# A change to a kernel

A Trainium2 kernel in raw Bass. Each change is traced through the code before it is run; then its result is given, and at the end why.

## The inputs

From the reference program:

~~~python
D_MODEL = 1024
BATCH = 1
SEQ = 256
DEPTH = 1
D_MIX = D_MODEL
CONV_WIDTH = D_MIX // 2
CONV_GROUPS = 8
CONV_K = 3
DN_WIDTH = D_MIX - CONV_WIDTH
DN_HEADS = 4
DN_HEAD_DIM = DN_WIDTH // DN_HEADS
DN_CONV_K = 4
DN_CHUNK = 64
IN_COLS = 3 * CONV_WIDTH + 4 * DN_WIDTH + 2 * DN_HEADS
MEM_LEN = 256
X_HEADS = 4
X_HEAD_DIM = D_MODEL // X_HEADS
PEER_HEADS = 8
PEER_KEYS = 128
PEER_EXPERTS = PEER_KEYS * PEER_KEYS
PEER_TOPK = 16
PEER_QDIM = 128
PEER_HALF = PEER_QDIM // 2
PEER_BLOCK = 128
EPS = 1e-6
DEPTH_2 = 2
GRID_W = 64
CTX_LEN = 256
N_MIXERS = 4
MIX_CONV = 0
MIX_POOL = 1
MIX_MLA = 2
MIX_CHUNK = 3
BRANCH = D_MODEL
CONV_WIDTH_2 = 31
POOL_WINDOWS = (2, 4, 8, 16)
POOL_GROUP = BRANCH // len(POOL_WINDOWS)
MLA_HEADS = D_MODEL // 128
MLA_NOPE = 128
MLA_ROPE = 64
MLA_V = 128
MLA_Q_RANK = 3 * D_MODEL // 8
MLA_KV_RANK = D_MODEL // 4
MLA_KVC = MLA_KV_RANK + MLA_ROPE
MLA_SCALE = (MLA_NOPE + MLA_ROPE) ** -0.5
ROPE_THETA = 10000.0
Q_BLOCK = 128
CHUNK = 128
def setup_inputs(seed=0):
    out = dict(first_inputs(seed))
    for name, value in second_inputs(seed + 1).items():
        if name != "x":
            out[name + "_2"] = value
    return out
def setup_inputs(seed=0):
    import zlib
    import numpy as np
    out = dict(_drawn_inputs(seed))
    spreads = {}
    factors = {'dn_norm': 5.277,
     'norm_x': 8.0,
     'norm_mem': 8.0,
     'norm_ffn': 15.006,
     'norm_final': 2.884,
     'norm_g_2': 3.661,
     'b_mod_2': 6.945,
     'cv_db_2': 8.0,
     'cv_ln_g_2': 7.356,
     'cv_ln_b_2': 33.805,
     'pl_scale_2': 6.447}
    for name, (base, spread) in spreads.items():
        noise = np.random.default_rng([zlib.crc32(name.encode()), seed]).standard_normal(out[name].shape)
        drawn = base * np.exp(spread * noise) if base else spread * noise
        out[name] = jnp.asarray(drawn.astype(out[name].dtype))
    for name, factor in factors.items():
        out[name] = (out[name] * factor).astype(out[name].dtype)
    return out
~~~

## The kernel

This version passes the check below. Parts that the changes do not touch are left out, as marked.

~~~python
from contextlib import ExitStack
import concourse.bass as bass
from concourse import mybir
F32 = mybir.dt.float32
U32 = mybir.dt.uint32
ALU = mybir.AluOpType
ACT = mybir.ActivationFunctionType
AX_X = mybir.AxisListType.X
P = 128
D = 1024
S = 256
KB = D // P
TT = S // P
# ... lines 14 to 21 left out
for _name, _w in (("norm_mix", 8), ("norm_x", 8), ("norm_mem", 8), ("norm_ffn", 8), ("norm_final", 8),
                  ("norm_g0", 8), ("norm_g1", 8), ("conv_w", TAPS * 4), ("dn_conv_w", DN_TAPS * 12),
                  ("dn_norm", 1), ("cv_dw", CV_TAPS * 8), ("cv_db", 8), ("ln_g", 8), ("ln_b", 8),
# ... lines 25 to 30 left out
for _name, _w in (("ones", P), ("eps", 1), ("one", 1), ("iota16", 16), ("ident", P), ("upto", P), ("whole", P),
# ... lines 32 to 37 left out
UNITS = (["q", "k", "v", "b", "c", "h", "z"] + ["mem_k0", "mem_k1", "mem_v0", "mem_v1"]
         + ["mix_out0", "mix_out1", "xq0", "xq1", "xo0", "xo1", "pq0", "pq1"]
         + [f"cv_ab{i}" for i in range(4)] + ["cv_g0", "cv_g1", "cv_out0", "cv_out1"]
         + ["pl_v0", "pl_v1", "pl_g0", "pl_g1", "grp", "pl_out0", "pl_out1"])
CHAIN_UNITS = [["q", "k", "v", "b", "c", "h", "z", "mem_k0", "mem_k1", "mem_v0", "mix_out0", "mix_out1", "xq0", "xq1", "mem_v1",
                "xo0", "xo1", "pq0", "pq1"],
               ["q", "k", "v", "b", "c", "h", "z", "mix_out0", "mix_out1", "xq0", "xq1", "xo0", "xo1", "pq0", "pq1"]]
LAST_UNITS = UNITS[UNITS.index("cv_ab0"):]
LOADS = [(t, u) for t in range(TT) for u in CHAIN_UNITS[t]] + [(2, u) for u in LAST_UNITS]
W_SLOTS = 3
PQ1_SLOT = 3
LOAD_SLOT = ([i % 3 for i in range(len(CHAIN_UNITS[0]) - 1)] + [PQ1_SLOT] + [1 - i % 2 for i in range(len(CHAIN_UNITS[1]))]
             + [i % 3 for i in range(len(LAST_UNITS))])
LOAD_NO = {tu: i for i, tu in enumerate(LOADS)}
LOAD_COUNT = [LOAD_SLOT[:i + 1].count(LOAD_SLOT[i]) for i in range(len(LOADS))]
PAIR_BANKS = 2
# ... lines 54 to 60 stand in the diff
    FIRST_LAST[_u] = _n
    _n += LAST_PAIRS[_u]
FILL_FROM = 9
FILLS = [{}, {}]
for _i, _n in enumerate([f"{u}{g}" for u in ("c", "h", "z") for g in range(4)]
                        + [f"{u}{h}{g}" for u in ("mem_k0", "mem_k1", "mem_v0") for h in "ab" for g in range(4)]):
    FILLS[0].setdefault(FILL_FROM + _i // 2, []).append((_n[:-1], int(_n[-1])))
for _i, _n in enumerate([f"mem_v1{h}{g}" for h in "ab" for g in range(4)]):
    FILLS[0].setdefault(35 + _i // 2, []).append((_n[:-1], int(_n[-1])))
for _i, _n in enumerate([f"{u}{g}" for u in ("c", "h", "z") for g in range(4)]):
    FILLS[1].setdefault(FILL_FROM - 1 + _i, []).append((_n[:-1], int(_n[-1])))
FILLED = [{s + 1: [u for u, g in f if g == 3] for s, f in FILLS[t].items()} for t in range(TT)]
# ... lines 73 to 77 left out
TILE_BANKS = 3
CHAIN_TILES = (["ss_q", "ss_k", "gcum", "gB", "ktok", "vtok", "KK", "QK", "NT"]
               + ["P2", "PT2", "TT2", "P4", "PT4", "TT4", "P8", "TT8", "Y32", "T16", "T32", "TT32", "Y64", "TT64"]
               + ["intraT", "u", "wT"])
TILES = []
for _t in range(TT):
    TILES += ["ss_x.0", "logits.0", "ss_mem.0", "ss_x.1"] if _t == 0 else ["logits.1"]
    TILES += [f"{n}.{_t}" for n in CHAIN_TILES]
    for _c in (2 * _t, 2 * _t + 1):
# ... lines 87 to 93 stand in the diff
ROUNDS = 2 * GROUPS
GATHERS = ROUNDS * TOPK
RING = 8
BATCH = 2
SLOTS = GATHERS // BATCH
PER_GROUP = 2 * TOPK // BATCH
PER_TILE = SLOTS // TT
AUX = ["rep0.0", "rep0.1"]
for _q in range(GROUPS):
# ... lines 103 to 119 left out
H3_PARTS = (slice(0, P), slice(P, S - G), slice(S - G, S))
EARLY = 2
def build(nc, x_t, mem_t, cols_d, c_d, const_d, small_d, keys_d, units_d, grp_d, mod_d, uv_d, out_d, dbg=None):
    with ExitStack() as ctx:
        def sb(name, shape, dt=F32):
            return ctx.enter_context(nc.sbuf_tensor(name, shape, dt))
        sems = {}
        def sem(name):
            if name not in sems:
                sems[name] = ctx.enter_context(nc.semaphore(name))
            return sems[name]
        hA = sb("hA", [P, KB, S])
        xn = sb("xn", [P, KB, S])
        rinv = sb("rinv", [P, 1, S])
        wring = sb("wring", [P, W_SLOTS, KB, 512])
# ... lines 135 to 137 left out
        modc = sb("modc", [P, 48])
        gmod = sb("gmod", [P, 2, KB])
# ... lines 140 to 149 left out
        ps = ctx.enter_context(nc.psum_tensor("ps", [P, 8, 512], F32))
        def col(name, i=0, n=1):
            return cols[:, COLS[name][0] + i:COLS[name][0] + i + n]
        def cst(name):
            return const[:, CONST[name][0]:CONST[name][0] + CONST[name][1]]
        ident, ones = cst("ident"), cst("ones")
        def area(first, n):
            return arena[:, first:first + n]
        def blocks(ap, b):
            return ap.rearrange("p (b t) -> p b t", b=b)
# ... lines 160 to 166 left out
        def tokens(t):
            return slice(t * P, (t + 1) * P)
# ... lines 169 to 182 left out
        pq = blocks(area(R + 4096, 1024), KB)
        keys = blocks(area(R + 5120, 1024), PH)
        M = R + 13 * 512
        qkv = blocks(area(M, 1536), 12)
        sq = blocks(area(M, 1024), KB)
        zT, oT = blocks(area(M, 512), 4), blocks(area(M + 1024, 512), 4)
        qkv_pad = area(M + 1536, 12 * 131).rearrange("p (b t) -> p b t", b=12)
        yT = blocks(area(M + 1536, 1024), KB)
        hc_pad = area(M + 2560, 4 * 130).rearrange("p (b t) -> p b t", b=4)
        M2 = M + 1536 + 12 * 131
        bT = blocks(area(M2, 512), 4)
        S_st = blocks(area(M2 + 512, 512), NH)
        norm2 = area(M2 + 1024, 1024)
        cT, o_norm = blocks(norm2[:, 0:512], 4), norm2[:, 512:1024]
# ... lines 197 to 199 left out
        M3 = M2 + 2048
        mem_kT = blocks(area(M3, 2048), KB)
# ... lines 202 to 221 left out
        hB = blocks(area(12288, 2048), KB)
        ypad = area(0, 8 * 286).rearrange("p (b t) -> p b t", b=KB)
        sgb = blocks(area(2304, 512), 2)
        odd_taps = area(2816, S)
        tap_diag = [area(a, CV_TAPS * P).rearrange("p (a c) -> p a c", a=CV_TAPS) for a in (M4, 14336)]
        yc, gT, ycn = (blocks(area(5120 + 2048 * i, 2048), KB) for i in range(3))
        vpad = area(14336, 8 * 272).rearrange("p (b t) -> p b t", b=KB)
        win = [area(16512 + 544 * i, 544).rearrange("p (b t) -> p b t", b=2) for i in range(4)]
# ... lines 230 to 235 stand in the diff
            counts[name] = counts.get(name, 0) + 1
            ins.then_inc(sem(name), 1)
            return counts[name]
        def signal(eng, name, n=1):
            counts[name] = counts.get(name, 0) + n
            eng.sem_inc(sem(name), n)
        def did(eng, ins, name):
            n = post(ins, name)
            eng.wait_ge(sem(name), n)
            return n
        def need(eng, name, n=1):
            eng.wait_ge(sem(name), n)
        def tile_bank(name):
            return 4 + TILE_NO[name] % TILE_BANKS
        def tile_ps(name):
            return ps[:, tile_bank(name), :]
        def tile_heads(name):
            return blocks(tile_ps(name), NH)
        def tile_ready(eng, name):
            eng.wait_ge(sem("tiles"), TILE_NO[name] + 1)
        def tile_used(ins, name):
            ins.then_inc(sem(f"tile_free{tile_bank(name)}"), 1)
        def tile_used_wait(eng, ins, name):
            tile_used(ins, name)
            eng.wait_ge(sem(f"tile_free{tile_bank(name)}"), TILE_NO[name] // TILE_BANKS + 1)
        def pair_ps(t, name):
            return ps[:, PAIR_NO[t, name] % PAIR_BANKS, :]
        def pair_ready(eng, t, name):
            eng.wait_ge(sem("pairs"), PAIR_NO[t, name] + 1)
        def pair_used_wait(eng, ins, t, name):
            n = PAIR_NO[t, name]
            ins.then_inc(sem(f"pair_free{n % PAIR_BANKS}"), 1)
            eng.wait_ge(sem(f"pair_free{n % PAIR_BANKS}"), n // PAIR_BANKS + 1)
        def last_ps(p):
            return ps[:, p % LAST_BANKS, :]
        def last_ready(eng, p):
            eng.wait_ge(sem("last_pairs"), p + 1)
        def last_used_wait(eng, ins, p):
            ins.then_inc(sem(f"last_free{p % LAST_BANKS}"), 1)
            eng.wait_ge(sem(f"last_free{p % LAST_BANKS}"), p // LAST_BANKS + 1)
        aux_ps = ps[:, 2, :]
        def aux_ready(eng, name):
            eng.wait_ge(sem("aux"), AUX_NO[name] + 1)
        def aux_used_wait(eng, ins, name):
            ins.then_inc(sem("aux_free"), 1)
            eng.wait_ge(sem("aux_free"), AUX_NO[name] + 1)
        def acc_ps(q):
            return ps[:, 7 if q % 2 else 3, 0:256]
        block = ctx.enter_context(nc.Block())
        @block.sync
        def _(sp):
            sp.dma_start(hA[:, :, tokens(0)], x_t[:, :, tokens(0)]).then_inc(sem("x_in0"), 16)
            sp.dma_start(cols[:], cols_d).then_inc(sem("cols_in"), 16)
            for n, (t, u) in enumerate(LOADS):
# ... lines 290 to 293 left out
                if (t, u) == (2, "cv_ab2"):
                    sp.wait_ge(sem("chain_done"), TT)
                    sp.wait_ge(sem("row_free6"), GATHERS // RING)
                    sp.wait_ge(sem("row_free7"), GATHERS // RING)
                elif before and before[-1][0] == 2:
                    sp.wait_ge(sem("last_pairs"), FIRST_LAST[before[-1][1]] + LAST_PAIRS[before[-1][1]])
                elif slot == PQ1_SLOT:
                    sp.wait_ge(sem("pairs"), PAIR_NO[t, "xo1"] + 1)
                elif before:
                    b, v = before[-1]
                    sp.wait_ge(sem("pairs"), PAIR_NO[b, v + "b" if v.startswith("mem") else v] + 1)
                if u == "cv_g0":
                    sp.dma_start(count_inv, const_d[:, NCONST_KEPT:]).then_inc(sem("count_in"), 16)
                if u == "grp":
                    sp.dma_start(wring[:, slot, 0:4, :].rearrange("p k n -> p (k n)"), grp_d).then_inc(sem(f"w_in{slot}"), 16)
                else:
                    a = UNITS.index(u)
                    sp.dma_start(weights(t, u).rearrange("p k n -> p (k n)"),
                                 units_d[a if a < UNITS.index("grp") else a - 1]).then_inc(sem(f"w_in{slot}"), 16)
                if n == 0:
                    sp.dma_start(mem_n, mem_t).then_inc(sem("mem_in"), 16)
                if n == 2:
                    sp.dma_start(hA[:, :, tokens(1)], x_t[:, :, tokens(1)]).then_inc(sem("x_in1"), 16)
            for i in range(4):
                need(sp, "result", 2 * (i + 1))
                sp.dma_start(out_d[:, 2 * i:2 * i + 2], hB[:, 2 * i:2 * i + 2]).then_inc(sem("stored"), 16)
# ... lines 320 to 336 left out
        def _(pe):
            def tile_begin(name):
                n = TILE_NO[name]
                if n >= TILE_BANKS:
                    pe.wait_ge(sem(f"tile_free{tile_bank(name)}"), n // TILE_BANKS)
                return tile_ps(name)
            def sum_channels(name, src, width, ready=None):
                out = tile_begin(name)
                for k in range(KB):
                    if ready:
                        ready(k)
                    mm = pe.matmul(out[:, 0:width], lhsT=ones, rhs=src[:, k, :], start=(k == 0), stop=(k == KB - 1))
                post(mm, "tiles")
            def pair_begin(t, name, first_half):
                n = PAIR_NO[t, name]
                if first_half:
                    load = LOAD_NO[t, name.rstrip("ab") if name.startswith("mem") else name]
                    pe.wait_ge(sem(f"w_in{LOAD_SLOT[load]}"), 16 * LOAD_COUNT[load])
# ... lines 355 to 372 left out
            def quarter(t, name, g):
# ... lines 374 to 376 left out
                half = "ab".index(name[-1]) if memory else 0
# ... lines 378 to 402 left out
                post(mm, "tiles")
# ... lines 404 to 474 left out
                post(mm, "tiles")
# ... lines 476 to 483 left out
                        post(pe.matmul(out, lhsT=ones, rhs=norm2[:, 512 * i:512 * (i + 1)], start=True, stop=True), "tiles")
# ... lines 485 to 559 left out
                        post(mm, "tiles")
# ... lines 561 to 569 left out
                    post(mm, "tiles")
# ... lines 571 to 574 left out
                        post(mm, "tiles")
# ... lines 576 to 578 left out
                post(pe.matmul(out, lhsT=ones, rhs=o_norm, start=True, stop=True), "tiles")
# ... lines 580 to 601 left out
                    post(mm, "tiles")
# ... lines 603 to 609 left out
                    post(mm, "tiles")
# ... lines 611 to 622 left out
                    post(mm, "tiles")
# ... lines 624 to 640 left out
                        post(mm, "tiles")
# ... lines 642 to 670 left out
            post(pe.matmul(aux_ps[:, 0:2 * G], lhsT=ones, rhs=last_sums.rearrange("p i n -> p (i n)"), start=True, stop=True), "aux")
            def first_half():
                load = LOAD_NO[2, "cv_ab0"]
                w = wring[:, LOAD_SLOT[load]]
                pe.wait_ge(sem(f"w_in{LOAD_SLOT[load]}"), 16 * LOAD_COUNT[load])
                p = FIRST_LAST["cv_ab0"]
                out = last_ps(p)
                for t in range(TT):
# ... lines 679 to 681 left out
                    for j in range(2):
                        for k in range(KB):
                            mm = pe.matmul(out[:, j * S + t * P:j * S + (t + 1) * P], lhsT=w[:, k, j * P:(j + 1) * P],
                                           rhs=xn[:, k, tokens(t)], start=(k == 0), stop=(k == KB - 1))
                post(mm, "last_pairs")
            def last_half(u, i, rhs, ready=None, between=None):
                load = LOAD_NO[2, u]
                w = wring[:, LOAD_SLOT[load]]
                p = FIRST_LAST[u] + i
                if i == 0:
                    pe.wait_ge(sem(f"w_in{LOAD_SLOT[load]}"), 16 * LOAD_COUNT[load])
                if p >= LAST_BANKS:
                    pe.wait_ge(sem(f"last_free{p % LAST_BANKS}"), p // LAST_BANKS)
                out = last_ps(p)
                for j in range(2):
                    if j and between:
                        between()
                    for k in range(KB):
                        if ready and i == 0 and j == 0:
                            ready(k)
                        mm = pe.matmul(out[:, j * S:(j + 1) * S], lhsT=w[:, k, (2 * i + j) * P:(2 * i + j + 1) * P],
                                       rhs=rhs[:, k, :], start=(k == 0), stop=(k == KB - 1))
                post(mm, "last_pairs")
            def last_unit(u, rhs, ready=None):
                for i in range(2):
                    last_half(u, i, rhs, ready)
            def squared(n):
                return lambda k: need(pe, "last_squares", 4 * n + k // 2 + 1) if k % 2 == 0 else None
            first_half()
            last_half("cv_ab0", 1, xn)
            for i in range(1, 4):
                last_unit(f"cv_ab{i}", xn)
            last_unit("cv_g0", xn)
            last_half("cv_g1", 0, xn)
# ... lines 716 to 726 stand in the diff
                    need(pe, "conv_pe", 1)
                else:
                    need(pe, "conv_dve", k + 1)
                if k == 6:
                    need(pe, "conv_pe", 2)
                mm = pe.matmul(tile_ps("mean")[:, 0:S], lhsT=ones, rhs=yc[:, k, :], start=(k == 0), stop=(k == 6))
# ... lines 733 to 741 stand in the diff
            wg = wring[:, LOAD_SLOT[load]].rearrange("p k n -> p (k n)")[:, 0:2048].rearrange("p (k n) -> p k n", k=8)
            pe.wait_ge(sem(f"w_in{LOAD_SLOT[load]}"), 16 * LOAD_COUNT[load])
            for g in range(4):
                p = FIRST_LAST["grp"] + g
                pe.wait_ge(sem(f"last_free{p % LAST_BANKS}"), p // LAST_BANKS)
                need(pe, "pooled", g + 1)
                for j in range(2):
                    for k in range(2):
                        mm = pe.matmul(last_ps(p)[:, j * S:(j + 1) * S], lhsT=wg[:, 2 * g + k, j * P:(j + 1) * P],
                                       rhs=pooled[:, 2 * g + k, :], start=(k == 0), stop=(k == 1))
                post(mm, "last_pairs")
            last_unit("pl_out0", ycn, ready=lambda k: need(pe, "pl_y", k + 1))
            last_unit("pl_out1", ycn)
        @block.scalar
        def _(act):
            def go(ins, name):
                return did(act, ins, name)
# ... lines 759 to 763 left out
            def inverse_root(src, out, scale, name, tile=None):
                table(True)
                ins = act.activation(out, src, ACT.Ln, bias=cst("eps"), scale=scale)
                if tile:
                    tile_used_wait(act, ins, tile)
                else:
                    go(ins, "act_step")
                go(act.activation(out, out, ACT.Exp, scale=-0.5), name)
# ... lines 772 to 774 left out
            def repeated_tokens(q, i):
# ... lines 776 to 779 left out
                signal(act, "x_rep")
# ... lines 781 to 799 left out
            def h3_shift(part, blocks_of):
                n = H3_PARTS[part]
                need(act, "unshifted0", 2 * part + blocks_of + 1)
                for k in range(4 * blocks_of, 4 * blocks_of + 4):
                    ins = act.activation(xn[:, k, n], xn[:, k, n], ACT.Identity, bias=modc[:, k:k + 1])
# ... lines 805 to 830 left out
            def filled(t, u):
                pair_ready(act, t, u)
                if u == "c":
                    pair_used_wait(act, act.copy(cT, blocks(pair_ps(t, u), 4)), t, u)
                    signal(act, "cT")
                elif u == "z":
                    table(False)
                    pair_used_wait(act, act.activation(zT, blocks(pair_ps(t, u), 4), ACT.Silu), t, u)
                    signal(act, "zT")
                elif u.startswith("mem_k"):
                    b = 4 * int(u[5]) + 2 * "ab".index(u[6])
                    pair_used_wait(act, act.copy(mem_kT[:, b:b + 2, :], blocks(pair_ps(t, u), 2)), t, u)
# ... lines 843 to 847 left out
            def chain(t, step):
# ... lines 849 to 852 left out
                def tile_copy(name, dst, done):
                    tile_ready(act, f"{name}.{t}")
                    tile_used_wait(act, act.copy(dst, tile_heads(f"{name}.{t}")), f"{name}.{t}")
# ... lines 856 to 870 left out
                def qkv_in(i):
# ... lines 872 to 875 left out
                    pair_used_wait(act, act.copy(qkv_pad[:, 4 * i:4 * i + 4, 3:3 + P], blocks(pair_ps(t, u), 4)), t, u)
# ... lines 877 to 919 left out
                pair_used_wait(act, act.copy(bT, blocks(pair_ps(t, "b"), 4)), t, "b")
# ... lines 921 to 951 left out
                for c in (2 * t, 2 * t + 1):
# ... lines 953 to 955 left out
                    tile_used_wait(act, act.copy(oT[:, :, CHUNK * (c % 2):CHUNK * (c % 2 + 1)],
# ... lines 957 to 976 left out
                for g in range(2):
                    step()
                    need(act, "att_max", 2 * t + g + 1)
                    for i in range(2):
                        h_no = 2 * g + i
                        ins = act.activation(prob[:, h_no], tile_ps(f"att_s{g}.{t}")[:, i * S:(i + 1) * S], ACT.Exp,
                                             bias=tiny[:, 14, h_no:h_no + 1], scale=float(S) ** -0.5, accum_out=tiny[:, 15, h_no:h_no + 1])
                        if i:
                            tile_used_wait(act, ins, f"att_s{g}.{t}")
# ... lines 986 to 988 left out
                for g in range(2):
                    step()
                    tile_ready(act, f"att_p{g}.{t}")
                    tile_used_wait(act, act.copy(probT[:, 2 * g:2 * g + 2].rearrange("p h m t -> p (h m t)"), tile_ps(f"att_p{g}.{t}")), f"att_p{g}.{t}")
                    signal(act, "probT")
                for g in range(2):
                    step()
                    tile_ready(act, f"att_o{g}.{t}")
                    tile_used_wait(act, act.copy(ao[:, 4 * g:4 * g + 4], tile_heads(f"att_o{g}.{t}")), f"att_o{g}.{t}")
# ... lines 998 to 1008 left out
                tile_ready(act, f"ss_h2.{t}")
                inverse_root(tile_ps(f"ss_h2.{t}")[:, 0:P], rinv[:, 0, tokens(t)], 1.0 / D, "rinv", f"ss_h2.{t}")
                def score_copy(r, half):
                    name = f"scores{r}{half}.{t}"
                    tile_ready(act, name)
                    if t:
                        need(act, "routed", ROUNDS // 2)
                    dst = all_scores.rearrange("p (q r s n) -> p q r s n", q=4, r=2, s=2)[:, :, r, half, :]
                    tile_used_wait(act, act.copy(dst, tile_heads(name)), name)
                    signal(act, "scores")
# ... lines 1019 to 1034 left out
            def fill():
                for u in FILLED[0].get(at[0], ()):
# ... lines 1037 to 1041 left out
            def beside():
                if at[0] >= EARLY:
                    slot(at[0] - EARLY)
                for u in FILLED[1].get(at[0], ()):
                    if u != "h":
                        filled(1, u)
                at[0] += 1
            chain(1, beside)
            for s in range(CHAIN_STEPS[1] - EARLY, SLOTS):
                slot(s)
            tokens_out(GROUPS - 1)
            table(True)
# ... lines 1054 to 1064 stand in the diff
                    need(act, "glu", k - 1)
                go(act.activation(sgb[:, k % 2], last_ps(FIRST_LAST["cv_ab0"] + k)[:, S:], ACT.Sigmoid), "sig_b")
            def gate_silu(u, i):
                p = FIRST_LAST[u] + i
                last_ready(act, p)
                last_used_wait(act, act.activation(gT[:, 2 * i:2 * i + 2, :], blocks(last_ps(p), 2), ACT.Silu), p)
                signal(act, "gT")
            def sums_root(name, out, done):
                tile_ready(act, name)
                inverse_root(tile_ps(name)[:, 0:S], out, 1.0 / D, done, name)
# ... lines 1075 to 1077 left out
            gate_sigmoid(1)
            for i, b in enumerate((7, 6)):
                for tap in range(CV_TAPS):
                    post(act.activation(tap_diag[i][:, tap], ident, ACT.Copy, scale=col("cv_dw", 8 * tap + b)), "tap_diag")
                    if tap % 10 == 3 and 2 + 4 * i + tap // 10 < KB:
                        gate_sigmoid(2 + 4 * i + tap // 10)
                if i == 0:
                    gate_sigmoid(5)
            for i in range(3):
# ... lines 1087 to 1094 stand in the diff
            table(True)
            for i in range(4):
                need(act, "centred", i + 1)
                last = post(act.activation(sq_all[:, 2 * i:2 * i + 2, :], yc[:, 2 * i:2 * i + 2, :], ACT.Square), "last_squares")
            need(act, "last_squares", last)
            sums_root("var", rms[:, 0], "last_root")
            table(False)
            for k in range(KB):
                if k == 5:
# ... lines 1104 to 1117 stand in the diff
                last_used_wait(act, act.copy(vpad[:, 2 * i:2 * i + 2, 8:8 + S], blocks(last_ps(p), 2)), p)
                signal(act, "vpad", 1)
            table(False)
            for i in range(4):
                gate_silu("pl_g0", i)
        @block.vector
        def _(dve):
            V = nc.vector
            def go(ins, name="dve_step"):
                return did(dve, ins, name)
            B4 = [P, 2, TOPK, TOPK]
            def route(step, r):
                m = r % (ROUNDS // TT)
# ... lines 1131 to 1133 left out
                def done(ins):
                    post(ins, "route")
                if step == 1:
                    if r % (ROUNDS // TT) < 2:
                        need(dve, "scores", 4 * (r // (ROUNDS // TT)) + 2 * (m + 1))
# ... lines 1139 to 1153 left out
                elif step == 5:
                    so_far()
                    done(V.tensor_copy(topf, topi))
                    done(V.tensor_tensor(cand.rearrange("p (a b) -> p a b", a=TOPK), topv[:, 0].unsqueeze(2).broadcast_to(B4[:1] + B4[2:]),
                                         topv[:, 1].unsqueeze(1).broadcast_to(B4[:1] + B4[2:]), ALU.add))
# ... lines 1159 to 1196 left out
            def group_done(q):
# ... lines 1198 to 1201 left out
                aux_used_wait(dve, V.tensor_tensor(h[:, 1], y[:, 1], h[:, 1], ALU.add), f"back{q}")
# ... lines 1203 to 1208 left out
            def h3_normed(part, blocks_of):
                n = H3_PARTS[part]
                for k in range(4 * blocks_of, 4 * blocks_of + 4):
                    ins = V.scalar_tensor_tensor(out=xn[:, k, n], in0=hA[:, k, n], scalar=gain_both[:, k:k + 1], in1=both[:, 0, n],
                                                 op0=ALU.mult, op1=ALU.mult)
                post(ins, "unshifted0")
            def h3_final(part, blocks_of):
                n = H3_PARTS[part]
                for k in range(4 * blocks_of, 4 * blocks_of + 4):
                    ins = V.scalar_tensor_tensor(out=hB[:, k, n], in0=hA[:, k, n], scalar=col("norm_final", k), in1=rms[:, 0, n],
# ... lines 1219 to 1265 left out
            def chain(t, step):
# ... lines 1267 to 1271 left out
                    go(V.tensor_tensor(x[:, k], h[:, k], col(gain, k.start, n).unsqueeze(2).broadcast_to([P, n, P]), ALU.mult), "xn")
                def rooted(u, dst, done):
                    pair_ready(dve, t, u)
                    pair_used_wait(dve, V.tensor_tensor(dst, blocks(pair_ps(t, u), 4), r.broadcast_to([P, 4, P]), ALU.mult), t, u)
                    signal(dve, done)
                def residual(u, half, gain):
                    k = slice(4 * half, 4 * half + 4)
                    pair_ready(dve, t, u)
                    pair_used_wait(dve, V.tensor_tensor(h[:, k], blocks(pair_ps(t, u), 4), h[:, k], ALU.add), t, u)
# ... lines 1281 to 1289 left out
                    go(V.tensor_tensor(x, x, r.broadcast_to([P, KB, P]), ALU.mult), "xn")
                else:
                    go(V.tensor_copy(qkv_pad[:, :, 0:3], qkv_halo[:]), "pads")
                def qkv_conv(i):
                    need(dve, "qkv_in", 3 * t + i + 1)
                    for b in range(4 * i, 4 * i + 4, 4):
                        for tap in range(DN_TAPS):
                            for k in range(b, b + 4):
                                w = col("dn_conv_w", 12 * tap + k)
                                src = qkv_pad[:, k, tap:tap + P]
                                if tap == 0:
                                    last = post(V.tensor_scalar(qkv[:, k], src, w, None, ALU.mult), "dn_tap")
                                else:
                                    need(dve, "dn_tap", last - 3)
                                    last = post(V.scalar_tensor_tensor(out=qkv[:, k], in0=src, scalar=w, in1=qkv[:, k],
# ... lines 1305 to 1318 left out
                tile_used_wait(dve, V.tensor_tensor(tiny[:, 3], lg[:, 4:8], col("dt_bias", 0, NH), ALU.add), f"logits.{t}")
# ... lines 1320 to 1332 left out
                if t == 0:
                    dve.wait_ge(sem("mem_in"), 16)
                    need(dve, "rinv_mem", 1)
                    for k in range(KB):
                        last = post(V.scalar_tensor_tensor(out=mem_n[:, k], in0=mem_n[:, k], scalar=col("norm_mem", k), in1=rinv_mem,
# ... lines 1338 to 1352 left out
                tile_used_wait(dve, V.tensor_tensor(tiny[:, 11], tile_ps(f"gcum.{t}")[:, 4:8], tiny[:, 9], ALU.subtract), f"gcum.{t}")
                signal(dve, "gcum")
                need(dve, "egB", t + 1)
                tile_used_wait(dve, V.tensor_tensor(E, tile_heads(f"gB.{t}"), each(tiny[:, 9]), ALU.subtract), f"gB.{t}")
# ... lines 1357 to 1365 left out
                tile_used_wait(dve, V.tensor_tensor(kdec, tile_heads(f"ktok.{t}"), each(egd), ALU.mult), f"ktok.{t}")
                tile_ready(dve, f"vtok.{t}")
                tile_used_wait(dve, V.tensor_tensor(vbeta, tile_heads(f"vtok.{t}"), each(beta), ALU.mult), f"vtok.{t}")
# ... lines 1369 to 1372 left out
                tile_used_wait(dve, V.tensor_tensor(Y, tile_heads(f"KK.{t}"), E, ALU.mult), f"KK.{t}")
# ... lines 1374 to 1377 left out
                tile_used_wait(dve, V.tensor_tensor(intra, tile_heads(f"QK.{t}"), E, ALU.mult), f"QK.{t}")
# ... lines 1379 to 1382 left out
                tile_used_wait(dve, V.tensor_tensor(T_T, tile_heads(f"NT.{t}"), mask("ident"), ALU.add), f"NT.{t}")
                signal(dve, "TT_ready")
                def next_power(n):
                    tile_ready(dve, f"PT{n}.{t}")
                    tile_used_wait(dve, V.tensor_copy(NT, tile_heads(f"PT{n}.{t}")), f"PT{n}.{t}")
                    signal(dve, "NT_ready")
                def gather_up(name, dst, op, done):
                    tile_used_wait(dve, V.tensor_tensor(dst, dst, tile_heads(f"{name}.{t}"), op), f"{name}.{t}")
# ... lines 1391 to 1407 left out
                tile_used_wait(dve, V.tensor_copy(T_, tile_heads(f"T16.{t}")), f"T16.{t}")
# ... lines 1409 to 1418 left out
                def short_conv():
                    need(dve, "bT", t + 1)
                    for i in range(TAPS):
                        for b in range(4):
                            src, w = hc_pad[:, b, i:i + P], col("conv_w", 4 * i + b)
                            if i == 0:
                                last = post(V.tensor_scalar(yT[:, b], src, w, None, ALU.mult), "c_tap")
                            else:
                                need(dve, "c_tap", last - 3)
                                last = post(V.scalar_tensor_tensor(out=yT[:, b], in0=src, scalar=w, in1=yT[:, b],
# ... lines 1429 to 1433 left out
                for c in (2 * t, 2 * t + 1):
# ... lines 1435 to 1438 left out
                    if c:
                        tile_ready(dve, f"wS{c}")
                        tile_used_wait(dve, V.tensor_tensor(v_new[rows], u_tok[rows], tile_heads(f"wS{c}")[rows], ALU.subtract), f"wS{c}")
# ... lines 1442 to 1447 left out
                    if c < 3:
                        tile_ready(dve, f"dS{c}")
                        if c:
                            tile_used_wait(dve, V.tensor_tensor(S_st, S_aged, tile_heads(f"dS{c}"), ALU.add), f"dS{c}")
                        else:
                            tile_used_wait(dve, V.tensor_copy(S_st, tile_heads("dS0")), "dS0")
# ... lines 1454 to 1513 left out
                go(V.tensor_tensor(x, x, r.broadcast_to([P, KB, P]), ALU.mult), "xn")
# ... lines 1515 to 1519 left out
            def fill():
                for m in range(counts.get("mod_dot", 0), counts.get("mod_dot", 0) + MOD_STEP.get(at[0], 0)):
# ... lines 1522 to 1526 left out
                    post(V.tensor_tensor_reduce(out=w, in0=w, in1=silu_c, scale=1.0, scalar=0.0,
                                                op0=ALU.mult, op1=ALU.add, accum_out=modc[:, m:m + 1]), "mod_dot")
                if "h" in FILLED[0].get(at[0], ()):
                    gated_conv(0)
                at[0] += 1
            def gated_conv(t):
# ... lines 1533 to 1539 left out
                pair_used_wait(dve, V.tensor_tensor(hc_pad[:, :, 2:2 + P], blocks(pair_ps(t, "h"), 4), cT, ALU.mult), t, "h")
            chain(0, fill)
            at[0] = 0
            def beside():
                if at[0] >= EARLY:
                    slot(at[0] - EARLY)
                if "h" in FILLED[1].get(at[0], ()):
# ... lines 1547 to 1557 left out
            h_last, x_last, f_last, r_last = hA[:, :, n], xn[:, :, n], hB[:, :, n], rms[:, :, n]
            go(V.tensor_tensor(last_sq[:, 0], h_last, h_last, ALU.mult))
            go(V.tensor_tensor(last_sq[:, 1], last_sq[:, 0], each_token(gain2[:]), ALU.mult))
            go(V.tensor_reduce(last_sums, last_sq.rearrange("p i k n -> p i n k"), AX_X, ALU.add), "last_sums")
            go(V.tensor_tensor(x_last, h_last, each_token(gain_both[:]), ALU.mult))
            go(V.tensor_tensor(f_last, h_last, each_token(col("norm_final", 0, KB)), ALU.mult))
            need(dve, "h3_root", 5)
            go(V.tensor_tensor(root1[:, :, n], r_last, r_last, ALU.mult))
            go(V.tensor_tensor(both[:, 0, n], root1[:, 0, n], aux_ps[:, G:2 * G], ALU.mult), "h3_mean")
            go(V.tensor_tensor(f_last, f_last, each_block(r_last), ALU.mult), "h3")
            need(dve, "h3", 5)
            need(dve, "h3_root", 6)
# ... lines 1570 to 1580 stand in the diff
                last_used_wait(dve, V.tensor_tensor(ypad[:, k, 15:15 + S], last_ps(p)[:, 0:S], sgb[:, k % 2], ALU.mult), p)
                signal(dve, "glu", 1)
            def conv_taps(b, first=0, end=CV_TAPS):
                last = counts.get("tap", 0)
                n = P if b == 6 else S
                for tap in range(first, end):
                    w = col("cv_dw", 8 * tap + b)
                    x = ypad[:, b, tap:tap + n]
                    acc = odd_taps[:, 0:n] if tap % 2 else yc[:, b, 0:n]
                    if tap == 0:
                        last = post(V.tensor_scalar(acc, x, w, col("cv_db", b), ALU.mult, ALU.add), "tap")
                    elif tap == 1:
                        last = post(V.tensor_scalar(acc, x, w, None, ALU.mult), "tap")
                    else:
                        need(dve, "tap", last - 1)
                        last = post(V.scalar_tensor_tensor(out=acc, in0=x, scalar=w, in1=acc, op0=ALU.mult, op1=ALU.add), "tap")
                if end == CV_TAPS:
                    need(dve, "tap", last)
                    go(V.tensor_tensor(yc[:, b, 0:n], yc[:, b, 0:n], odd_taps[:, 0:n], ALU.add), "conv_dve")
# ... lines 1600 to 1609 left out
            for i in range(4):
                yi = yc[:, 2 * i:2 * i + 2]
                last = post(V.tensor_tensor(yi, yi, rms.broadcast_to([P, 2, S]), ALU.subtract), "centred")
            need(dve, "centred", last)
            need(dve, "last_root", 1)
            for k in range(KB):
                post(V.tensor_tensor(ycn[:, k], yc[:, k], rms[:, 0], ALU.mult), "standard")
            need(dve, "gT", 3)
            for k in range(KB):
                if k == 6:
# ... lines 1620 to 1627 stand in the diff
                        k = 2 * i + j
                        ins = V.scalar_tensor_tensor(out=dst[:, k], in0=last_ps(p)[:, j * S:(j + 1) * S],
                                                     scalar=modc[:, 24 * layer + 16 + k:24 * layer + 17 + k], in1=src[:, k],
                                                     op0=ALU.mult, op1=ALU.add)
                        if j == 0:
                            go(ins)
# ... lines 1634 to 1644 stand in the diff
                need(dve, "vpad", g + 1)
                src, n = vpad[:, 2 * g:2 * g + 2, :], 272
                for i in range(g + 1):
                    step = 1 << i
                    n -= step
                    go(V.tensor_tensor(win[i][:, :, 0:n], src[:, :, 0:n], src[:, :, step:step + n], ALU.add))
                    src = win[i]
                first = 8 - w // 2
                inv = count_inv[:, g * S:(g + 1) * S].unsqueeze(1).broadcast_to([P, 2, S])
                o = pooled[:, 2 * g:2 * g + 2, :]
                go(V.tensor_tensor(o, src[:, :, first:first + S], inv, ALU.mult))
                go(V.tensor_tensor(o, o, vpad[:, 2 * g:2 * g + 2, 8:8 + S], ALU.subtract), "pooled")
            for g in range(4):
                p = FIRST_LAST["grp"] + g
                need(dve, "gT", 4 + 4)
                last_ready(dve, p)
                for j in range(2):
                    k = 2 * g + j
                    ins = V.scalar_tensor_tensor(out=ycn[:, k], in0=last_ps(p)[:, j * S:(j + 1) * S], scalar=col("pl_scale", k),
                                                 in1=gT[:, k], op0=ALU.mult, op1=ALU.mult)
                    if j == 0:
                        go(ins)
                    else:
                        last_used_wait(dve, ins, p)
                signal(dve, "pl_y", 2)
            gated_residual("pl_out0", hA, hB, 1, "result")
def kernel(**inputs):
# ... lines 1672 to 1682 left out
    w_in = a["w_in"][0]
    g = {n: w_in[:, 512 * i:512 * (i + 1)] for i, n in enumerate(("b", "c", "h", "q", "k", "v", "z"))}
    kv, cv, pv = a["w_xkv"][0], a["cv_w_in_2"][0], a["pl_w_in_2"][0]
    for i in range(2):
        s = slice(512 * i, 512 * (i + 1))
# ... lines 1688 to 1694 left out
    grp = np.ascontiguousarray(a["pl_w_grp_2"][0].reshape(4, 2, P, 256).transpose(2, 0, 1, 3).reshape(P, 2048))
# ... lines 1696 to 1737 left out
~~~

## The check

Each version is built for the chip and then run in the instruction-level simulator with its race detector on. The run must end, and the outputs must be finite and agree with the reference within bounds. A version can fail by a data race, a semaphore race, a deadlock, NaN or inf, wrong values, a read of memory that it has not written, or a refusal by the build. The simulator fills memory that was never written with NaN and refuses most reads of bytes that still belong to an earlier tile.

## Change 1, to the kernel above

~~~diff
--- before.py
+++ after.py
@@ -54,7 +54,7 @@
 PAIRS = [(t, f"{u}{h}") for t in range(TT) for u in CHAIN_UNITS[t] for h in (("a", "b") if u.startswith("mem") else ("",))]
 PAIR_NO = {p: i for i, p in enumerate(PAIRS)}
 LAST_BANKS = 4
-LAST_PAIRS = {u: (4 if u == "grp" else 2) for u in LAST_UNITS}
+LAST_PAIRS = {u: {"grp": 4, "cv_out1": 3}.get(u, 2) for u in LAST_UNITS}
 FIRST_LAST = {}
 _n = 0
 for _u in LAST_UNITS:
@@ -87,7 +87,7 @@
         TILES += ([f"wS{_c}"] if _c else []) + [f"o{_c}"] + ([f"dS{_c}"] if _c < 3 else [])
     TILES += [f"{n}.{_t}" for n in ("ss_o", "ss_h1", "att_s0", "att_s1", "att_p0", "att_p1", "att_o0", "att_o1", "ss_h2",
                                     "scores00", "scores01", "scores10", "scores11")]
-TILES += ["mean", "var", "ss_m1"]
+TILES += ["conv6", "mean", "var", "ss_m1.0", "ss_m1.1"]
 TILE_NO = {n: i for i, n in enumerate(TILES)}
 G = 32
 GROUPS = S // G
@@ -230,6 +230,7 @@
         pooled = blocks(area(18944, 2048), KB)
         count_inv = area(20992, 1024)
         sq_all = blocks(area(M3, 2048), KB)
+        h4_sums = blocks(area(M2, 512), 2)
         rms, root1, both = (area(M3 + 2048 + S * i, S).unsqueeze(1) for i in range(3))
         counts = {}
         def post(ins, name):
@@ -716,11 +717,11 @@
             for i, (b, first, n) in enumerate(((7, 0, S), (6, P, P))):
                 need(pe, "tap_diag", CV_TAPS * (i + 1))
                 need(pe, "glu", b + 1)
-                out = tile_begin("ss_m1")[:, 0:n] if i else ps[:, 7, 0:n]
+                out = tile_begin("conv6")[:, 0:n] if i else ps[:, 7, 0:n]
                 for tap in range(CV_TAPS):
                     mm = pe.matmul(out, lhsT=tap_diag[i][:, tap, :], rhs=ypad[:, b, first + tap:first + tap + n],
                                    start=(tap == 0), stop=(tap == CV_TAPS - 1))
-                post(mm, "conv_sums")
+                post(mm, "tiles" if i else "conv_sums")
             tile_begin("mean")
             for k in (0, 1, 2, 3, 4, 5, 7, 6):
                 if k == 7:
@@ -733,9 +734,39 @@
             post(mm, "tiles")
             last_half("cv_g1", 1, xn, between=lambda: sum_channels("var", sq_all, S, squared(0)))
             last_unit("cv_out0", ycn, ready=lambda k: need(pe, "cv_y", k + 1))
-            last_unit("cv_out1", ycn)
-            sum_channels("ss_m1", sq_all, S, squared(1))
-            last_unit("pl_v0", xn, ready=lambda k: need(pe, "shifted", k + 1))
+            last_half("cv_out1", 0, ycn)
+            def by_tile(u, i, p, t, j, rhs, ready=None):
+                w = wring[:, LOAD_SLOT[LOAD_NO[2, u]]]
+                out = last_ps(p)[:, j * S + t * P:j * S + (t + 1) * P] if u == "pl_v0" else last_ps(p)[:, j * P:(j + 1) * P]
+                for k in range(KB):
+                    if ready:
+                        ready(k)
+                    mm = pe.matmul(out, lhsT=w[:, k, (2 * i + j) * P:(2 * i + j + 1) * P], rhs=rhs[:, k, tokens(t)],
+                                   start=(k == 0), stop=(k == KB - 1))
+                return mm
+            def tile_sums(t):
+                need(pe, "h4_sums", t + 1)
+                out = tile_begin(f"ss_m1.{t}")
+                for i in range(2):
+                    mm = pe.matmul(out[:, 0:P], lhsT=ones, rhs=h4_sums[:, i, tokens(t)], start=(i == 0), stop=(i == 1))
+                post(mm, "tiles")
+            for t in range(TT):
+                p = FIRST_LAST["cv_out1"] + 1 + t
+                pe.wait_ge(sem(f"last_free{p % LAST_BANKS}"), p // LAST_BANKS)
+                by_tile("cv_out1", 1, p, t, 0, ycn)
+                if t:
+                    tile_sums(0)
+                post(by_tile("cv_out1", 1, p, t, 1, ycn), "last_pairs")
+            load = LOAD_NO[2, "pl_v0"]
+            pe.wait_ge(sem(f"w_in{LOAD_SLOT[load]}"), 16 * LOAD_COUNT[load])
+            p = FIRST_LAST["pl_v0"]
+            pe.wait_ge(sem(f"last_free{p % LAST_BANKS}"), p // LAST_BANKS)
+            by_tile("pl_v0", 0, p, 0, 0, xn, lambda k: need(pe, "shifted", k + 1))
+            tile_sums(1)
+            by_tile("pl_v0", 0, p, 0, 1, xn)
+            by_tile("pl_v0", 0, p, 1, 0, xn, lambda k: need(pe, "shifted", KB + k + 1))
+            post(by_tile("pl_v0", 0, p, 1, 1, xn), "last_pairs")
+            last_half("pl_v0", 1, xn)
             for n in ("pl_v1", "pl_g0", "pl_g1"):
                 last_unit(n, xn)
             load = LOAD_NO[2, "grp"]
@@ -1054,11 +1085,6 @@
             aux_ready(act, "h3.2")
             inverse_root(aux_ps[:, 0:G], rms[:, 0, H3_PARTS[2]], 1.0 / D, "h3_root")
             h3_second_root(2)
-            def shifted():
-                for k in range(KB):
-                    need(act, "unshifted", k + 1)
-                    last = post(act.activation(xn[:, k], xn[:, k], ACT.Identity, bias=modc[:, 24 + k:25 + k]), "shifted")
-                need(act, "shifted", last)
             def gate_sigmoid(k):
                 last_ready(act, FIRST_LAST["cv_ab0"] + k)
                 if k >= 2:
@@ -1087,8 +1113,9 @@
                 gate_silu("cv_g0", i)
             act.wait_ge(sem("conv_sums"), 1)
             go(act.activation(yc[:, 7], ps[:, 7, 0:S], ACT.Identity, bias=col("cv_db", 7)), "conv_pe")
-            act.wait_ge(sem("conv_sums"), 2)
-            go(act.activation(yc[:, 6, P:S], tile_ps("ss_m1")[:, 0:P], ACT.Identity, bias=col("cv_db", 6)), "conv_pe")
+            tile_ready(act, "conv6")
+            tile_used_wait(act, act.activation(yc[:, 6, P:S], tile_ps("conv6")[:, 0:P], ACT.Identity, bias=col("cv_db", 6)), "conv6")
+            signal(act, "conv_pe")
             tile_ready(act, "mean")
             tile_used_wait(act, act.activation(rms[:, 0], tile_ps("mean")[:, 0:S], ACT.Copy, scale=1.0 / D), "mean")
             signal(act, "mean_sb", 1)
@@ -1104,14 +1131,30 @@
                     gate_silu("cv_g0", 3)
                 need(act, "standard", k + 1)
                 go(act.activation(ycn[:, k], ycn[:, k], ACT.Silu, bias=col("ln_b", k), scale=col("ln_g", k)), "ln_silu")
-            for i in range(4):
+            def h4_squares(i, n):
+                return act.activation(sq_all[:, 2 * i:2 * i + 2, n], hA[:, 2 * i:2 * i + 2, n], ACT.Square)
+            def tile_root(t):
+                tile_ready(act, f"ss_m1.{t}")
+                inverse_root(tile_ps(f"ss_m1.{t}")[:, 0:P], rms[:, 0, tokens(t)], 1.0 / D, "last_root", f"ss_m1.{t}")
+            def shifted(t, half):
+                for k in range(4 * half, 4 * half + 4):
+                    need(act, "unshifted", KB * t + k + 1)
+                    post(act.activation(xn[:, k, tokens(t)], xn[:, k, tokens(t)], ACT.Identity, bias=modc[:, 24 + k:25 + k]), "shifted")
+            for i in range(3):
                 need(act, "h4", 2 * (i + 1))
                 if i == 0:
                     table(True)
-                last = post(act.activation(sq_all[:, 2 * i:2 * i + 2, :], hA[:, 2 * i:2 * i + 2, :], ACT.Square), "last_squares")
-            need(act, "last_squares", last)
-            sums_root("ss_m1", rms[:, 0], "last_root")
-            shifted()
+                go(h4_squares(i, slice(0, S)), "h4_squares")
+            need(act, "h4", 8)
+            go(h4_squares(3, tokens(0)), "h4_squares")
+            tile_root(0)
+            shifted(0, 0)
+            need(act, "h4", 10)
+            go(h4_squares(3, tokens(1)), "h4_squares")
+            shifted(0, 1)
+            tile_root(1)
+            shifted(1, 0)
+            shifted(1, 1)
             for i in range(4):
                 p = FIRST_LAST["pl_v0"] + i
                 last_ready(act, p)
@@ -1570,11 +1613,6 @@
             go(V.tensor_tensor(both[:, :, n], both[:, :, n], r_last, ALU.mult))
             go(V.tensor_tensor(x_last, x_last, each_block(both[:, :, n]), ALU.mult))
             go(V.tensor_tensor(x_last, x_last, each_token(modc[:, 0:KB]), ALU.add), "shifted_last")
-            def norm_mod(src, gain, by):
-                for k in range(KB):
-                    last = post(V.scalar_tensor_tensor(out=xn[:, k], in0=src[:, k], scalar=gain[:, k:k + 1], in1=by,
-                                                       op0=ALU.mult, op1=ALU.mult), "unshifted")
-                need(dve, "unshifted", last)
             def glu(k):
                 p = FIRST_LAST["cv_ab0"] + k
                 need(dve, "sig_b", k + 1)
@@ -1620,8 +1658,10 @@
                     need(dve, "gT", 4)
                 need(dve, "ln_silu", k + 1)
                 post(V.tensor_tensor(ycn[:, k], ycn[:, k], gT[:, k], ALU.mult), "cv_y")
-            def gated_residual(unit0, src, dst, layer, name):
-                for i in range(4):
+            def gated_residual(unit0, src, dst, layer, name, pairs=4, between=None):
+                for i in range(pairs):
+                    if between:
+                        between(i)
                     p = FIRST_LAST[unit0] + i
                     last_ready(dve, p)
                     for j in range(2):
@@ -1634,11 +1674,42 @@
                         else:
                             last_used_wait(dve, ins, p)
                     signal(dve, name, 2)
-            gated_residual("cv_out0", hB, hA, 0, "h4")
+            def squares_added(i, n):
+                need(dve, "h4_squares", i + 1 if n.start == 0 else 5)
+                new = sq_all[:, 2 * min(i, 3):2 * min(i, 3) + 2, n]
+                first = sq_all[:, 0:2, n] if i == 1 else h4_sums[:, :, n]
+                go(V.tensor_tensor(h4_sums[:, :, n], first, new, ALU.add), "h4_sums" if i == 3 else "dve_step")
+            def norm_mod(t, half):
+                for k in range(4 * half, 4 * half + 4):
+                    last = post(V.scalar_tensor_tensor(out=xn[:, k, tokens(t)], in0=hA[:, k, tokens(t)], scalar=gmod[:, 1, k:k + 1],
+                                                       in1=rms[:, 0, tokens(t)], op0=ALU.mult, op1=ALU.mult), "unshifted")
+                need(dve, "unshifted", last)
+            def tile_residual(t):
+                p = FIRST_LAST["cv_out1"] + 1 + t
+                last_ready(dve, p)
+                for j in range(2):
+                    k = 6 + j
+                    ins = V.scalar_tensor_tensor(out=hA[:, k, tokens(t)], in0=last_ps(p)[:, j * P:(j + 1) * P],
+                                                 scalar=modc[:, 16 + k:17 + k], in1=hB[:, k, tokens(t)], op0=ALU.mult, op1=ALU.add)
+                    if j == 0:
+                        go(ins)
+                    else:
+                        last_used_wait(dve, ins, p)
+                signal(dve, "h4", 2)
+            gated_residual("cv_out0", hB, hA, 0, "h4", 3, between=lambda i: squares_added(i - 1, slice(0, S)) if i == 2 else None)
             go(V.memset(vpad[:, :, 0:8], 0.0))
             go(V.memset(vpad[:, :, 8 + S:], 0.0))
+            squares_added(2, slice(0, S))
+            tile_residual(0)
+            squares_added(3, tokens(0))
             need(dve, "last_root", 2)
-            norm_mod(hA, gmod[:, 1], rms[:, 0])
+            norm_mod(0, 0)
+            tile_residual(1)
+            norm_mod(0, 1)
+            squares_added(3, tokens(1))
+            need(dve, "last_root", 3)
+            norm_mod(1, 0)
+            norm_mod(1, 1)
             dve.wait_ge(sem("count_in"), 16)
             for g in range(4):
                 w = 2 << g
~~~

### Trace

**1. Hunks, in order.**
- `LAST_PAIRS`: cv_out1 goes to 3 pairs, which moves every later pair number.
- `TILES`: the tail becomes conv6, mean, var, ss_m1.0, ss_m1.1.
- `h4_sums`: new [P,2,256] view at arena M2.
- PE conv: block 6 uses tile conv6 and posts `tiles`.
- PE tail: `by_tile` and `tile_sums`; cv_out1's second half and pl_v0's first half run by token tile.
- ACT: old `shifted` removed; conv6 released as a tile; `h4_squares`, `tile_root`, new `shifted(t, half)`.
- DVE: old `norm_mod` removed; `gated_residual` gains `pairs` and `between`; `squares_added`, new `norm_mod`, `tile_residual`, new order.

**2. Pair numbers.** The values are cv_ab0..3 = 0..7, cv_g0 = 8,9, cv_g1 = 10,11, cv_out0 = 12,13, cv_out1 = 14,15,16, pl_v0 = 17,18, pl_v1 = 19,20, pl_g0 = 21,22, pl_g1 = 23,24, grp = 25..28, pl_out0 = 29,30, pl_out1 = 31,32. Do consumers that step from a first unit still land correctly? `gated_residual("cv_out0", ..., 3, ...)` takes 12, 13, 14; `tile_residual` takes 15, 16; ACT's `FIRST_LAST["pl_v0"] + i` takes 17..20; pl_g0's silu takes 21..24; the final residual takes 29..32. PE posts `last_pairs` once per number in that order, including one post per `t` for 15 and 16. The numbering agrees.

**3. Bank frees.** p=15 is bank 3 and waits `last_free3` ≥ 3, from pairs 3, 7, 11; pair 11 is `gate_silu("cv_g0", 3)`. p=16 is bank 0 and waits ≥ 4 (0, 4, 8, 12). p=17, bank 1, waits ≥ 4 (through 13). p=18 waits `last_free2` ≥ 4 (through 14). p=19 waits `last_free3` ≥ 4, supplied by `tile_residual(0)`. p=20 waits `last_free0` ≥ 5, supplied by `tile_residual(1)`. Each release of a bank precedes the PE's next fill, so increments by DVE and ACT on one semaphore are chained through PE.

**4. Weight slots.** pl_v0 follows cv_g1 in slot 2: its load waits `last_pairs` ≥ 12. pl_g0 follows cv_out1 in slot 1 and waits 14+3 = 17, which is the post of pair 16, the last reader of cv_out1. The removed `last_unit("pl_v0", ...)` carried the `w_in` wait for i=0; the new lines repeat it before `by_tile("pl_v0", 0, p, 0, 0, ...)`. cv_out1's wait remains inside `last_half("cv_out1", 0, ycn)`.

**5. Partial accumulation in one bank.** In bank 1, four groups of 128 columns each begin with `start=(k == 0)`. The Trainium skill's PSUM page says that such a start clears written bits over the whole bank but leaves data. Does a start damage an open group? No: each group reaches k=7 before the next starts, and `tile_sums` goes to banks 4..6. The columns `j*S + t*P` form the [2,256] layout that ACT copies; cv_out1 uses `j*P`, matching `tile_residual`.

**6. Tile ring.** Let conv6 be N. Posts run conv6, mean, var (inside cv_g1's second half), ss_m1.0, ss_m1.1, the order of `TILES`. ss_m1.0 shares conv6's bank and waits for conv6's release, made by ACT's `tile_used_wait(..., "conv6")`. ss_m1.1 shares mean's bank, released at the mean copy. ACT's `conv_pe` 2 now comes from `signal` after that completed wait, so PE's `need(pe, "conv_pe", 2)` still follows the data. `conv_sums` now only reaches 1, and the printed wait asks for 1. Lines 1600 to 1609 are left out and decide nothing here.

**7. First trips of the new chain.** DVE finishes pair 12 (h4=2), then 13 (h4=4). ACT squares blocks 0,1 and 2,3, so `h4_squares`=2. At i=2 `between` calls `squares_added(1, slice(0, S))`, needing 2; its `first` is `sq_all[:, 0:2]`, and it writes all of `h4_sums` before any read of it. Pair 14 then gives h4=6, ACT makes count 3, and `squares_added(2)` needs 3. Each add passes through `go`, so the next read of `h4_sums` waits on completion.

**8. Does the circle between three engines close into a deadlock?**
- Pair 15 is posted without waiting on sums. `tile_residual(0)` gives h4=8; ACT squares tile 0 (count 4).
- `squares_added(3, tokens(0))` needs i+1 = 4 and posts `h4_sums`=1. PE, midway through pair 16, runs `tile_sums(0)`.
- ACT `tile_root(0)` makes `last_root` 2 (var made 1). DVE `norm_mod(0, 0)` posts `unshifted` 1..4; ACT `shifted(0, 0)` consumes them.
- Pair 16 needs only PE's remaining matmuls. `tile_residual(1)` makes h4=10; ACT squares tile 1 (count 5), then waits on `unshifted` 5..8, which `norm_mod(0, 1)` posts.
- `squares_added(3, tokens(1))` has start 128, so it needs 5: present. `h4_sums`=2.
- PE's pl_v0 first group needs `shifted` 1..8, all posted before ACT waits for ss_m1.1. Then `tile_sums(1)`, `last_root` 3, `unshifted` 9..16, `shifted` 9..16.

Every wait has an earlier producer; no cycle exists.

**9. Overlapping accesses.** While PE reads `h4_sums` tile 0, DVE writes tile 1's columns: disjoint. The same holds for `rms` tile 1 being rooted beside `norm_mod(0, 1)`, and `xn` tile 1 beside PE's tile 0 reads. Is the first overwrite of `xn` safe? Its prior readers, through cv_g1 pair 11, precede pair 12 on PE, which DVE awaited. `sq_all` was last read by var's matmuls, also before pair 12. `rms` was last read by the `standard` multiplies, which ACT awaited through `need(act, "standard", k + 1)`.

**10. Same-engine hazards.** `norm_mod` reads `hA` blocks 6,7 of tile 0 after `last_used_wait` and the intervening adds. The first j in `tile_residual` uses `go`. `h4_squares` uses `go`, so DVE's reads follow landed writes. `shifted` is posted without a final self-wait: do later ACT instructions touch that `xn`? The pl_v copies read PSUM and write vpad, so none does. PE's count waits rely on ACT completing in order; the Trainium skill calls its queue strict FIFO.

**11. Where `h4_sums` lies.** It covers M2..M2+512, formerly bT, whose chain readers finished before `chain_done`. R and M4 are left out, so the distance to `pooled` and `count_inv` (ending at 22016) cannot be formed. S_st and norm2 lie after it, and `sq_all` starts at M2+2048. No printed line places a live final-stage view on it.

**12. Operands and values.** `h4_sums` adds take two SBUF inputs at partition 0; `tile_residual` takes one PSUM input. Summing four squared block pairs and then two matmuls by ones gives all 1024 channels, scaled by `1.0 / D`. The memsets of vpad borders follow pair 14, hence follow PE's tap_diag reads.

**13. Weighing.** No fault emerged. The riskiest new access is `h4_sums` at M2, whose address is only partly visible; its reuse across tiles is closed by `need(pe, "h4_sums", t + 1)` and the disjoint `tokens(t)`. The forecast is a pass, with residual doubt for the unseen arena layout.

Verdict before the run: it passes the check (chance of passing: 85 in 100).

### Result

The version passed the check. It also gave the right result on a Trainium2 chip.

## Why change 1 passed

A near version deadlocked:

~~~text
DeadlockException: Deadlock detected!
simulate(): machine quiescent with 45 timeline(s) still parked — deadlock:
  core 0 I-10020: parked on SemWait { wait: SyncWait { sync_type: semaphore, id: 96, ant_name: Some("barrier_Pool_Activation_PE_DVE_SP_gather"), wait_mode: sem_ge_imm, wait_value: Some(4), wait_reg: None }, receive_overhead_ns: 8 }
  core 0 I-142: parked on SemWait { wait: SyncWait { sync_type: semaphore, id: 113, ant_name: Some("last_pairs"), wait_mode: sem_ge_imm, wait_value: Some(12), wait_reg: None }, receive_overhead_ns: 0 }
[cut]
~~~

From that version to this one:

~~~diff
--- before.py
+++ after.py
@@ -722,5 +722,5 @@
                     mm = pe.matmul(out, lhsT=tap_diag[i][:, tap, :], rhs=ypad[:, b, first + tap:first + tap + n],
                                    start=(tap == 0), stop=(tap == CV_TAPS - 1))
-                post(mm, "conv_sums")
+                post(mm, "tiles" if i else "conv_sums")
             tile_begin("mean")
             for k in (0, 1, 2, 3, 4, 5, 7, 6):
@@ -1114,5 +1114,5 @@
             act.wait_ge(sem("conv_sums"), 1)
             go(act.activation(yc[:, 7], ps[:, 7, 0:S], ACT.Identity, bias=col("cv_db", 7)), "conv_pe")
-            act.wait_ge(sem("conv_sums"), 2)
+            tile_ready(act, "conv6")
             tile_used_wait(act, act.activation(yc[:, 6, P:S], tile_ps("conv6")[:, 0:P], ACT.Identity, bias=col("cv_db", 6)), "conv6")
             signal(act, "conv_pe")
~~~

The change adds `"conv6"` to `TILES`, so every later tile number rises by one. `tile_ready` waits for `TILE_NO[name] + 1` on `tiles`, so each tile needs exactly one post there. That rule comes from the code. The line that keeps it is `post(mm, "tiles" if i else "conv_sums")`, with `tile_ready(act, "conv6")` on ACT.

The near version posted both convolutions on `conv_sums`. ACT's `act.wait_ge(sem("conv_sums"), 2)` was met, but `tiles` stayed one short: after the mean matmuls it equalled `TILE_NO["mean"]`, and `tile_ready(act, "mean")` wants one more. ACT parked there and never made the squares behind `squared(0)`. PE runs that sum between the two halves of cv_g1's second pair, so pair 11 was never posted and `last_pairs` stopped at 11.

The message shows I-142 parked on `last_pairs` at 12. That fits SP's wait before loading pl_v0 into cv_g1's slot: 10 + 2 = 12. The engine of I-142 is not named, so this pairing is likely; ACT's own parked wait is not among the printed lines.

In the passing version conv6's post restores the count, and the rest of the chain runs on.

The trace in hindsight. Step 6 decided it: "Posts run conv6, mean, var" in "the order of `TILES`", with `conv_sums` reaching only 1 and the wait asking for 1. The near version broke just that. Step 8 then closed the three-engine circle. Step 9 names two overlaps that cannot happen, though its conclusion holds. After its full-width adds, which complete before `h4_sums` is posted, DVE writes tile 1 of `h4_sums` only in `squares_added(3, tokens(1))`, after `need(dve, "last_root", 2)`, which follows PE's read of tile 0. ACT roots `rms` tile 1 only after `squares_added(3, tokens(1))`, which follows the completed `norm_mod(0, 1)`. Step 4 leans on `before`, defined in left-out lines, and step 11 on unseen addresses and on an assumed end of bT's readers. The pass settles the doubt about `h4_sums` at M2 for the simulator's run, and the right result on the chip agrees.

To carry over. When a tile is added to a numbered list whose waits compare one shared counter with the tile's number, check that its producer posts that counter exactly once, in list order, and that no old semaphore still takes the post.
